# A change to a kernel

A Trainium2 kernel in raw Bass. Each change is traced through the code before it is run; then its result is given, and at the end why.

## The inputs

From the reference program:

~~~python
D_MODEL = 1024
BATCH = 1
SEQ = 256
DEPTH = 2
GRID_W = 64
CTX_LEN = 256
HEAD_DIM = 64
ATTN_SCALE = HEAD_DIM ** -0.5
BLOCK = 128
N_MIX_HEADS = D_MODEL // HEAD_DIM
A_HEADS = N_MIX_HEADS // 2
A_KV_HEADS = A_HEADS // 4
A_WINDOW = 128
B_HEADS = N_MIX_HEADS - A_HEADS
NA_KH_MAX = 8
NA_KW = 16
NA_QCOLS = 16
NA_KCOLS = 32
C_HEADS = D_MODEL // (2 * HEAD_DIM)
C_VDIM = 2 * HEAD_DIM
ROPE_THETA = 10000.0
ROPE_AXIS_DIM = HEAD_DIM // 2
FF_DIM = 256 * math.ceil(8 * D_MODEL / (3 * 256))
N_EXPERTS = 8
TOP_K = 2
EXPERT_FF = 7 * D_MODEL // 2
LN_EPS = 1e-5
N_EVEN = (DEPTH + 1) // 2
N_ODD = DEPTH // 2
DN_ALPHA = (2 * DEPTH) ** 0.25
DN_BETA = (8 * DEPTH) ** -0.25
MASK_VALUE = -1e30
A_Q = A_HEADS * HEAD_DIM
A_KV = A_KV_HEADS * HEAD_DIM
B_W = B_HEADS * HEAD_DIM
AB_SPLITS = [A_Q, A_Q + A_KV, A_Q + 2 * A_KV, A_Q + 2 * A_KV + B_W, A_Q + 2 * A_KV + 2 * B_W]
AB_IN = A_Q + 2 * A_KV + 3 * B_W
AB_OUT = A_Q + B_W
C_QK = C_HEADS * 2 * HEAD_DIM
~~~

The reference program's inputs, by name, type and shape:

~~~text
x: float32 [1, 256, 1024]
c: float32 [1, 1024]
ctx: float32 [1, 256, 1024]
c_ctx: float32 [1024]
w_mod: float32 [2, 1024, 6144]
b_mod: float32 [2, 6144]
ln_g: float32 [2, 2, 1024]
ln_b: float32 [2, 2, 1024]
w_in_ab: float32 [1, 1024, 2304]
w_out_ab: float32 [1, 1024, 1024]
sink_a: float32 [1, 8]
rpb_b: float32 [1, 8, 15, 31]
w_in_c: float32 [1, 1024, 3072]
w_out_c: float32 [1, 1024, 1024]
lam_c: float32 [1, 4, 64]
subln_c: float32 [1, 128]
w_ffn_up: float32 [1, 1024, 5632]
w_ffn_down: float32 [1, 2816, 1024]
w_router: float32 [1, 1024, 8]
w_exp_up: float32 [1, 8, 1024, 7168]
w_exp_down: float32 [1, 8, 3584, 1024]
~~~

## The kernel

This version passes the check below. Parts that the changes do not touch are left out, as marked.

~~~python
import math
from contextlib import ExitStack
import numpy as np
import concourse.bass as bass
from concourse import mybir
F32 = mybir.dt.float32
F32R = mybir.dt.float32r
U32 = mybir.dt.uint32
I32 = mybir.dt.int32
ALU = mybir.AluOpType
ACT = mybir.ActivationFunctionType
AX = mybir.AxisListType
P = 128
D = 1024
KT = D // P
SEQ = 256
CTX = 256
BLK = 4
TOK = BLK * P
DEPTH = 2
HD = 64
GRID_W = 64
ROWS = SEQ // GRID_W
# ... lines 24 to 34 left out
EFF = 3584
EFT = EFF // P
# ... lines 37 to 41 left out
CW = 2048
# ... lines 43 to 46 left out
LANE = 32
RING = 4
MRING = 8
DR = 2 * ROWS - 1
DC = 2 * NKW - 1
ZL = 2 * GRID_W - 1
C_ID, C_ROT, C_MA, C_MB, C_COS, C_SIN, C_IOTA = 0, 128, 256, 768, 832, 1088, 1344
C_ALL = 1352
NS = 3
BIG = 2 * P
SMALLS = NS * LANE
PARTS = SEQ // LANE
NC = NE * PARTS
# ... lines 60 to 96 left out
def item_constants():
# ... lines 98 to 102 left out
    cm[:, M_SUM:M_SUM + LANE] = np.tile(np.eye(LANE, dtype=np.float32), (P // LANE, 1))
# ... lines 104 to 121 left out
def trunk(nc, x, ctx_in, vecs, consts, item_consts, w_mod, ln_g, ln_b, w_in_ab, w_out_ab, sink_a, rpb, w_in_c,
          w_out_c, lam_c, subln, w_up, w_down, w_router, w_eup, w_edown, out):
    ctx = ExitStack()
    with ctx:
        base = 16512
        def sb(name, shape, dt, off):
            return nc.alloc_sbuf_tensor_at(name, shape, dt, offset=base + off)
        def sem(name):
            return ctx.enter_context(nc.semaphore(name))
        K = 1024
        X = sb("X", [P, BLK, D], F32, 0)
        HH = sb("HH", [P, KT, TOK], F32R, 16 * K)
        HL = sb("HL", [P, KT, TOK], F32R, 32 * K)
        ROWS_AT = sb("ROWS_AT", [P, KT, TOK], F32, 32 * K)
        RAW = sb("RAW", [P, RING, CW], F32, 48 * K)
        WH = sb("WH", [P, 2, CW], F32R, 80 * K)
        WL = sb("WL", [P, 2, CW], F32R, 96 * K)
        CN = sb("CN", [P, C_ALL], F32, 112 * K)
        o = 112 * K + 5440
        assert 4 * C_ALL <= 5440
        ZERO = sb("ZERO", [P, 512], F32, o); o += 2048
        VT = sb("VT", [P, 160], F32, o); o += 640
        ST = sb("ST", [P, KT, LANE], F32, o); o += 1024
# ... lines 145 to 150 left out
        R0 = 125 * K
        assert o <= R0, o
        F = sb("F", [P, KT, TOK], F32, R0)
        ROWS_PRE = sb("ROWS_PRE", [P, 2, 512], F32, R0 + 58 * K)
        RAWF = sb("RAWF", [P, 2, CW], F32, R0 + 16 * K)
        QT = sb("QT", [P, 8, TOK], F32, R0)
        KTT = sb("KTT", [P, 8, TOK], F32, R0 + 16 * K)
        V0 = sb("V0", [P, BLK, 640], F32, R0 + 32 * K)
        BIAS = sb("BIAS", [P, 2, B_HEADS, SEQ], F32, R0 + 42 * K)
        V1 = sb("V1", [P, BLK, D], F32, R0 + 32 * K)
# ... lines 161 to 165 left out
        OSB = sb("OSB", [P, D], F32, R0 + 78 * K)
        OSBX = sb("OSBX", [P, D], F32, R0 + 52 * K)
# ... lines 168 to 170 left out
        GT = sb("GT", [P, FT, TOK], F32, R0)
        GH = sb("GH", [P, 2, 4, TOK], F32R, R0 + 44 * K)
        GL = sb("GL", [P, 2, 4, TOK], F32R, 16 * K)
        T = sb("T", [P, 2, 512], F32, R0 + 60 * K)
        SUMH = sb("SUMH", [P, 2, 4, CTX], F32R, R0 + 44 * K)
        SUML = sb("SUML", [P, 2, 4, CTX], F32R, R0 + 52 * K)
        DIFH = sb("DIFH", [P, 4, CTX], F32R, R0 + 64 * K)
        DIFL = sb("DIFL", [P, 4, CTX], F32R, R0 + 68 * K)
        COMB = sb("COMB", [P, 512], F32, R0 + 80 * K)
        COMC = ZERO
        GATE = sb("GATE", [P, 2, D], F32, R0 + 64 * K)
        LNR = sb("LNR", [P, 2, D], F32, R0 + 72 * K)
        TMP = sb("TMP", [P, 512], F32, R0 + 80 * K)
        WR = sb("WR", [P, KT, LANE], F32, 113 * K)
        LSUM = sb("LSUM", [P, SEQ], F32, R0 + 48 * K)
        NST = EFT // 4
# ... lines 187 to 189 left out
        WITH2 = 4
        GATHERS = (3, 4)
        order = [(who, "u", st, kq) for st in range(NST) for who, kq in up_order]
        order += [(who, "d", st, 0) for st in range(NST) for who in (0, 1, "big", 2)]
# ... lines 194 to 200 stand in the diff
        THREES = 5
        order1 = [(0, "u", st, kq) for st in range(LEAD) for kq in range(4)]
        st0, j0 = SINGLE
        order1 += [(j0, "u", st0, 0), (j0, "u", st0, 1), ("big", "u", 0, 0), (j0, "u", st0, 2), (j0, "u", st0, 3)]
        for p, ((st0, j0), (st1, j1)) in enumerate(PAIRS[:THREES]):
            for (st, j), kqs, big in (((st0, j0), (0, 1), 0), ((st0, j0), (2, 3), None), ((st1, j1), (0,), 1),
                                      ((st1, j1), (1, 2), 2), ((st1, j1), (3,), None)):
                order1 += [(j, "u", st, kq) for kq in kqs]
                if big is not None:
                    order1.append(("big", "u", *divmod(1 + 3 * p + big, 4)))
        for n, ((st0, j0), (st1, j1)) in enumerate(PAIRS[THREES:]):
            st = 4 + n
            order1 += [(j0, "u", st0, 0), ("big", "u", st, 0), (j0, "u", st0, 1), ("big", "u", st, 1),
                       (j0, "u", st0, 2), (j0, "u", st0, 3), ("big", "u", st, 2), (j1, "u", st1, 0), (j1, "u", st1, 1),
                       (j1, "u", st1, 2), ("big", "u", st, 3), (j1, "u", st1, 3)]
        assert 1 + 3 * THREES == 4 * 4 and len(PAIRS) - THREES == NST - 4
        assert sorted(map(str, order1)) == sorted(map(str, order[:len(order1)]))
        order1 += order[len(order1):]
        CPI = len(order)
        BPI = 6 * NST
# ... lines 221 to 226 stand in the diff
        FS = sb("FS", [P, KT, NS * LANE], F32, 0)
        SEL = sb("SEL", [P, 2, NS * P], F32, 3 * K)
        GA = sb("GA", [P, EFT, BIG], F32, 16 * K)
        HE = sb("HE", [P, KT, BIG], F32R, 44 * K)
        LE = sb("LE", [P, KT, BIG], F32R, 52 * K)
        TH = sb("TH", [P, 2, 4, BIG], F32R, 44 * K)
        BH = sb("BH", [P, 2, CW], F32R, 60 * K)
        RAWA = sb("RAWA", [P, 4, CW], F32, 76 * K)
        RAWAL = sb("RAWAL", [P, 4, CW], F32R, 76 * K)
        GATE3 = sb("GATE3", [P, D], F32, R0 + 32 * K)
        TMP3 = sb("TMP3", [P, 512], F32, R0 + 36 * K)
        BACK = sb("BACK", [P, NS, 2 * P], F32, 112 * K + 512)
        BACKR = sb("BACKR", [P, NS, 2 * P], F32R, 112 * K + 512)
        YG = sb("YG", [P, NS - 1, 512], F32, 0)
        YLB = sb("YLB", [P, NS, 512], F32R, 32 * K)
# ... lines 242 to 250 stand in the diff
        GS = sb("GS", [P, NS, EFT, LANE], F32, R0 + 40 * K)
        o = R0 + 40 * K + 4 * NS * EFT * LANE
        MT = sb("MT", [P, 2, 512], F32, o); o += 4096
        AF = sb("AF", [P, 2, 512], F32, o); o += 4096
        TL = sb("TL", [P, 2, 4, BIG], F32R, 52 * K)
        SSIL = sb("SSIL", [P, NS, P], F32, o); o += 4 * NS * P
        assert o <= R0 + 60 * K
# ... lines 258 to 271 stand in the diff
            return FR0[:, k, :] if k < 4 else FR1[:, k - 4, :] if k < 6 else FR2[:, k - 6, :]
        TOKEN_PARTS = (((0, FR0),), ((4, FR1), (6, FR2)))
        MX = lambda g: SM[:, (g % 2) * 8:(g % 2) * 8 + 8]
        MM = lambda g: SM[:, 16 + (g % 2) * 4:20 + (g % 2) * 4]
# ... lines 276 to 298 left out
        POS = SR[:, 144:288].rearrange("p (b c) -> p b c", b=2)
# ... lines 300 to 308 left out
        def mod_row(u):
            if u < MOD_PRE:
                return ROWS_PRE[:, u, 0:256].rearrange("p (h q) -> p h q", h=2)
            return ROWS_AT[:, 4 + u % 2 * 2:6 + u % 2 * 2, TOK - P:TOK]
# ... lines 313 to 339 left out
        for st in range(FT // 2):
# ... lines 341 to 354 left out
        C_OUT1 = len(chunks)
# ... lines 356 to 361 left out
        for part in (("mod", 0), ("mod", 1), ("mod", 2), ("weight", 0), ("mod", 3), ("weight", 1),
                     ("mod", 4), ("mod", 5), ("mod", 6), ("mod", 7)):
            loads.append(part)
            m_next += part[0] == "mod"
# ... lines 366 to 371 left out
        assert m_next == MOD_UNITS * MQ
        early = [("weight", 0), ("weight", 1)]
        pos = {key: i for i, key in enumerate(key for key in loads if key not in early)}
        def raw(kind, c):
            if (kind, c) in early:
                return RAWF[:, c, :]
            return RAW[:, pos[kind, c] % RING, :]
        def landed(kind, c):
            if (kind, c) in early:
                return s_early[c], 16
            return s_landed[pos[kind, c] % RING], 16 * (pos[kind, c] // RING + 1)
        def kview(kind, t):
            k = {"s": 8, "m": 4, "h": 2}[kind]
            return t[:, 0:CW // 2 if kind == "h" else CW].rearrange("p (k n) -> p k n", k=k)
        def width(c):
            return CW // 2 if chunks[c][0] == "h" else CW
        s_const = sem("constants_landed")
        s_x = [sem(f"x_half_landed{half}") for half in range(2)]
        s_small = sem("small_inputs_landed")
        s_wr = sem("router_weights_landed")
# ... lines 392 to 398 stand in the diff
        s_lo = sem("weights_lo_ready")
        s_khalf = sem("first_contraction_half_used")
        s_fold = sem("norm_rows_folded")
        s_vt = sem("vectors_transposed")
# ... lines 403 to 488 left out
        s_ini = sem("expert_buffers_cleared")
# ... lines 490 to 622 left out
        def rope_tiles(l, i):
            if l == 0:
                tiles = {0: [(QT, 0), (QT, 1)], 1: [(QT, 2), (QT, 3)], 2: [(KTT, 0), (KTT, 1)]}.get(i, [])
                return [(2 * i + j, *t) for j, t in enumerate(tiles)]
            if i >= 8:
                return []
            return [(N_ROPE0 + 2 * i + j, QT if i < 4 else KTT, 2 * (i % 4) + j) for j in range(2)]
        N_ROPE0, N_ROPE = 6, 6 + 16
        def projection(l):
            every, lat = slice(0, TOK), slice(CTX, TOK)
            plan = []
            if l == 0:
                for i in range(2):
                    plan.append([(every, QT[:, 2 * i + j, :]) for j in range(2)])
                plan.append([(every, "keys of A")] + [(slice(P, 2 * P), V0[:, b, 0:P]) for b in range(BLK)])
                for i in range(2):
                    plan.append([(every, QT[:, 4 + 2 * i + j, :]) for j in range(2)])
# ... lines 640 to 642 left out
            else:
                for i in range(4):
                    plan.append([(slice(0, SEQ), QT[:, 2 * i + j, lat]) for j in range(2)])
# ... lines 646 to 650 left out
            return [(c0 + i, tiles) for i, tiles in enumerate(plan)]
        used = []
        t, kh_n, y_n = 0, 0, 0
        for l in range(2):
            for c, tiles in projection(l):
                t += len(tiles)
                kh_n += not tiles
                used.append((s_qps, t) if tiles else (s_khalf, kh_n))
            for nh in range(2):
                kh_n += 1
                y_n += len(ln_blocks(2 * l))
                used += [(s_khalf, kh_n), (s_yps, y_n)]
            if l == 0:
                used += [(s_up, 2), (s_up, 4)]
                used += [(s_prod, PROD * g + n) for g in range(FT // 2 - 1) for n in (5, 7)]
                used += [(s_dn, nh * (DU + 3) + u + 1 + 3 * (u == DU - 1)) for nh, u, _, _ in units]
        assert len(used) == C_MOE and t == NT0 + NT1
        block = ctx.enter_context(nc.Block())
        def ring_of(q, i):
# ... lines 670 to 693 stand in the diff
                q, ahead = q + CPI, 0
            else:
                ahead = 1
            if q in bigs:
                return s_bused, i * BPI + ((ahead - 1) * BPI + bigs.index(q) + 1)
            return s_sused, i * SPI + (ahead * SPI + smalls.index(q) + 1)
        def big_place(a, i):
            return (big_at1 if isinstance(i, int) else big_at)[a]
        def big_turn_bank(st, s):
            return 7 if (st, s) == (NST - 1, 1) else 6
        def unit_at(st, j, i):
            if isinstance(i, int) and st < LEAD:
                return UNITS1.index((st, j))
# ... lines 707 to 709 left out
        def small_used(who, what, st, h, i):
            if isinstance(i, int):
                return s_sused, i * SPI + (SPI + small_at1.index(order1.index((who, what, st, h))) + 1)
            return s_sused, i * SPI + (SPI + small_at.index(order.index((who, what, st, h))) + 1)
        def last_load(eng):
            eng.wait_ge(s_tab, 1)
            return eng.value_load(TAB[0:1, 0:1], min_val=1, max_val=NE - 1)
        @block.sync
        def _(sp):
            sp.dma_start(VR[:, :], vecs[0:112, :]).then_inc(s_const, 16)
            sp.dma_start(VRN[:, :], vecs[112:160, :]).then_inc(s_const, 16)
            sp.dma_start(CN[:, :], consts).then_inc(s_const, 16)
            def load_tokens(half):
                cols = slice(half * 512, (half + 1) * 512)
                for b in range(2):
                    sp.dma_start(X[:, b, cols], ctx_in[0, b * P:(b + 1) * P, cols]).then_inc(s_x[half], 16)
                    sp.dma_start(X[:, 2 + b, cols], x[0, b * P:(b + 1) * P, cols]).then_inc(s_x[half], 16)
            load_tokens(0)
            def load_mod(m):
                sp.dma_start(raw("mod", m), w_mod[m // MQ, m % MQ]).then_inc(landed("mod", m)[0], 16)
            order_of = {v: k for k, v in pos.items()}
            for what, c in loads:
                if (what, c) not in early and pos[what, c] >= RING:
                    before, cb = order_of[pos[what, c] - RING]
                    sp.wait_ge(s_lo if before == "weight" else s_modused, cb + 1)
                if what == "mod":
                    load_mod(c)
                else:
                    kind, src = chunks[c]
                    sp.dma_start(kview(kind, raw(what, c)), src).then_inc(landed(what, c)[0], 16)
                if (what, c) == ("weight", 1):
                    load_tokens(1)
# ... lines 742 to 748 stand in the diff
                    who, what, st, h = (order1 if isinstance(i, int) else order)[q]
                    if (what == "d") != (phase == "down"):
                        continue
                    if who not in e:
                        n = 3 if who == "big" else who
                        e[who] = sp.value_load(TAB[0:1, bass.ds(i + (TE + n * NI), 1)], min_val=0, max_val=NE - 1)
                    if not isinstance(i, int) or ring_of(q, i) >= MRING:
                        sp.wait_ge(*chunk_used(ring_before(q, i), i))
                    if what == "d":
                        src = w_edown[bass.ds(e[who], 1), h, st]
# ... lines 759 to 783 stand in the diff
                load_experts(i + 1, "up")
            load_experts(last_i, "down")
            sp.wait_ge(*chunk_used(2 - MRING, last_i + 1))
            sp.dma_start(LNR3[:, 0, :], ln_g[1, 1].partition_broadcast(P)).then_inc(s_lnr3, 16)
            sp.dma_start(LNR3[:, 1, :], ln_b[1, 1].partition_broadcast(P)).then_inc(s_lnr3, 16)
            for n, (b, half) in enumerate(((2, 0), (2, 1), (3, 0), (3, 1))):
                cols = slice(half * 512, (half + 1) * 512)
                sp.wait_ge(s_fin, n + 1)
                sp.dma_start(out[0, (b - 2) * P:(b - 1) * P, cols], X[:, b, cols]).then_inc(s_out, 16)
            sp.wait_ge(s_out, 64)
        @block.gpsimd
        def _(gp):
            gp.memset(ZP[:, :], 0.0).then_inc(s_zp, 1)
            gp.memset(ZERO[:, :], 0.0).then_inc(s_zero, 1)
            gp.memset(ST[:, :, 2:LANE], 0.0).then_inc(s_stz, 1)
            gp.dma_start(SINK[:, :], sink_a[0].partition_broadcast(P)).then_inc(s_small, 16)
            gp.dma_start(LAMP[:, :], lam_c[0].rearrange("a b -> (a b)").partition_broadcast(P)).then_inc(s_small, 16)
            gp.dma_start(SUBC[:, :], subln[0].rearrange("(p o) -> p o", o=1)).then_inc(s_small, 16)
            gp.wait_ge(s_zp, 1)
            for h in range(B_HEADS):
                gp.dma_start(ZP[h * DR:(h + 1) * DR, GRID_W - NKW:GRID_W - NKW + DC],
                             rpb[0, h, KH_MAX - ROWS:KH_MAX - ROWS + DR]).then_inc(s_zpl, 16)
            gp.wait_ge(s_zpl, 16 * B_HEADS)
            gp.wait_ge(s_modused, MQ * MOD_PRE)
            rows = ZP[:, 0:ZL]
            gp.dma_start(fbias, rows.unsqueeze(1).to_broadcast([B_HEADS * DR, GRID_W, ZL])).then_inc(s_fb, 16)
            gp.wait_ge(s_fb, 16)
            fb = fbias.rearrange("(h r) c z -> r h (c z)", h=B_HEADS)
            for r in range(ROWS):
                for kr in range(ROWS):
                    src = fb[kr - r + ROWS - 1][:, GRID_W - 1:GRID_W - 1 + GRID_W * (ZL - 1)]
                    src = src.rearrange("h (c y) -> c h y", y=ZL - 1)[:, :, 0:GRID_W]
                    p0 = (r % 2) * GRID_W
                    gp.dma_start(BIAS[p0:p0 + GRID_W, r // 2, :, kr * GRID_W:(kr + 1) * GRID_W], src)\
                        .then_inc(s_bl, 16)
            for p in range(3):
                if p % 2 == 0:
                    gp.wait_ge(s_otr, 16 if p == 0 else 20)
                else:
                    gp.wait_ge(s_ln, ln_before[p])
                gp.dma_start(LNR[:, 0, :], ln_g[p // 2, p % 2].partition_broadcast(P)).then_inc(s_lnr, 16)
                gp.dma_start(LNR[:, 1, :], ln_b[p // 2, p % 2].partition_broadcast(P)).then_inc(s_lnr, 16)
                if p == 2:
                    gp.dma_start(CM[:, :], item_consts).then_inc(s_cm, 16)
                    gp.memset(WR[:, :, :], 0.0).then_inc(s_wz, 1)
                    gp.wait_ge(s_wz, 1)
                    gp.dma_start(WR[:, :, 0:NE], w_router[0].rearrange("(k p) e -> p k e", p=P)).then_inc(s_wr, 16)
            gp.wait_ge(s_lnr, 96)
            gp.wait_ge(s_xh, ln_before[2] + 2)
# ... lines 833 to 840 stand in the diff
            def mm3(ps, ah, al, bh, bl, start, stop):
                mm(ps, ah, bh, start=start, stop=False)
                mm(ps, ah, bl, start=False, stop=False)
                return mm(ps, al, bh, start=False, stop=stop)
# ... lines 845 to 850 left out
            def mod_columns(u):
                pe.wait_ge(s_modrow, u + 1)
                bank, at = column_place(u)
                for h in range(2):
                    last = nc.tensor.transpose(PS[:, bank, at + h * P:at + (h + 1) * P], mod_row(u)[:, h, :], ident)
                last.then_inc(s_modcol, 1)
            def mod_chunk(m):
                u, q = divmod(m, MQ)
                bank, at = mod_place(u)
# ... lines 860 to 863 left out
                for k in range(2):
                    for j in range(4):
                        last = mm(PS[j * LANE:(j + 1) * LANE, bank, at:at + 256], ST[:, 2 * q + k, :], w[:, k, j, :],
# ... lines 867 to 925 left out
            def h_halves():
                for n, b in enumerate(ln_blocks(0)):
# ... lines 928 to 938 left out
                    for dt in range(KT):
                        bank, at = half_place(1, turn, dt)
# ... lines 941 to 944 left out
            def turn_latents(n):
# ... lines 946 to 950 left out
                for dt in range(KT):
                    bank, at = half_place(2, 0, dt)
# ... lines 953 to 956 left out
            def turn_context(part):
# ... lines 958 to 962 left out
                for dt in range(4 * part, 4 * part + 4):
                    bank, at = half_place(2, 1, dt)
# ... lines 965 to 1075 left out
            def attention0():
# ... lines 1077 to 1079 left out
                def scores(gi, b, g, units):
                    nk = n_keys(0, b)
                    for j in units:
# ... lines 1083 to 1085 left out
                        qt, half, kt = head_of(0, g, j)
# ... lines 1087 to 1136 left out
            def attention1():
                pe.wait_ge(s_qdr, NT0 + NT1)
                pe.wait_ge(s_rope, N_ROPE)
                def scores(i):
                    gi, (b, g) = NG0 + i, groups[1][i]
                    for j in range(4):
                        if i >= 1:
                            pe.wait_ge(s_exp, 4 * (gi - 1) + j + 1)
                        qt, half, kt = head_of(1, g, j)
# ... lines 1146 to 1350 left out
            def gather_small(dt):
                n = (NS - 1) * LANE
                for b in range(2):
                    last = mm(PS[:, 6, dt * n:(dt + 1) * n], X[:, 2 + b, dt * P:(dt + 1) * P],
                              SEL[:, b, LANE:SMALLS], start=(b == 0), stop=(b == 1))
                if dt == KT - 1:
                    last.then_inc(s_gat, 2)
            def gather(half):
                for dt in range(4 * half, 4 * half + 4):
                    at = dt % 4 * SMALLS
                    for b in range(2):
                        last = mm(PS[:, 2 + half, at:at + SMALLS], X[:, 2 + b, dt * P:(dt + 1) * P],
                                  SEL[:, b, 0:SMALLS], start=(b == 0), stop=(b == 1))
                last.then_inc(s_gat, 1)
            def scatter_split(bank, b, j, start, last_half=False):
                lo = YLB[:, j, :] if last_half else YLO[:, j, :] if j < 2 else YLX[:, :]
                at = BACKR[:, j, b * P:(b + 1) * P]
                mm(PS[:, bank, :], at, YSH[:, j, :], start=start, stop=False)
                return mm(PS[:, bank, :], at, lo, start=False, stop=(j == NS - 1))
# ... lines 1370 to 1380 left out
            def experts():
                def phases(i):
                    first = isinstance(i, int)
                    def big_up(st, kq):
                        a = 4 * st + kq
                        if st == 0 and kq % 2 == 0:
                            pe.wait_ge(s_he, i * 2 + (kq // 2 + 1))
# ... lines 1388 to 1393 left out
                        for g in range(2):
                            if kq == 0 and st >= 1:
                                pe.wait_ge(s_bmul if g else s_bsil, i * (2 * NST) + 2 * st)
                            if kq == 0 and st == 0 and g and not first:
                                pe.wait_ge(s_bsum, i * 4)
                            for k in range(2):
                                kt = kq * 2 + k
                                for s in range(2):
                                    sl = slice(s * P, (s + 1) * P)
                                    last = mm3(PS[:, 2 * g + s, :], HE[:, kt, sl], LE[:, kt, sl],
                                               wh[:, k, g, :], wl[:, k, g, :], kt == 0, kt == KT - 1)
                        last.then_inc(s_bused, 1)
                    def small_up(st, j, kq):
                        n = unit_at(st, j, i)
                        q = (order1 if first else order).index((j, "u", st, kq))
                        if kq == 0:
# ... lines 1410 to 1413 left out
                        if n == 0:
                            if first:
                                pe.wait_ge(s_gf0, kq + 1)
                            else:
                                pe.wait_ge(s_gev, i * 2 + (kq // 2 + 1))
# ... lines 1419 to 1430 stand in the diff
                        pe.wait_ge(s_sev, i * UPI + (n + 1))
                        if n >= 1:
                            pe.wait_ge(s_smul, i * UPI + n)
# ... lines 1434 to 1451 left out
                    def back_turn(part):
                        if part == 0:
# ... lines 1454 to 1457 left out
                        for m in range(4 * part, min(4 * part + 4, 2 * NS)):
# ... lines 1459 to 1477 left out
                    def small_down(nh, st, j, more):
                        q = order.index((j, "d", st, nh))
# ... lines 1480 to 1487 left out
                        pe.wait_ge(*expert_landed(q, i))
                        w = kview("m", expert_raw(q, i))
                        for k in range(4):
                            last = mm(PS[k * LANE:(k + 1) * LANE, 4 + j, :], GS[:, j, st * 4 + k, :], w[:, k, :],
                                      start=(st == 0), stop=(st == NST - 1))
                        last.then_inc(s_sused, 1)
                    def up_head():
                        for kq in range(4):
                            small_up(0, 0, kq)
# ... lines 1497 to 1565 left out
                    def up():
# ... lines 1567 to 1665 left out
        def _(act):
            fn = nc.scalar.activation
            done = [0]
            def split(upto):
                for c in range(done[0], min(upto, C_MOE)):
                    act.wait_ge(*landed("weight", c))
                    if c >= 2:
                        act.wait_ge(*used[c - 2])
# ... lines 1674 to 1678 left out
            def mod_row_out(u):
                bank, at = mod_place(u)
# ... lines 1681 to 1777 left out
            def attention1():
# ... lines 1779 to 1789 left out
                def squares(i):
                    q, g = i // 4, i % 4
                    act.wait_ge(s_osb, i + 1)
                    for h in range(2):
                        at = 2 * g + h
                        fn(TQ[:, :], osb1(q)[:, at * P:(at + 1) * P], ACT.Square,
                           accum_out=SS(q)[:, at:at + 1]).then_inc(s_sqa, 1)
# ... lines 1797 to 1842 left out
            def modulate(h, turn, dts):
                l, seg = h // 2, 3 * (h % 2)
                half, toks = half_tokens(h, turn)
                for dt in dts:
                    act.wait_ge(s_hps, h_before[h] + turn * KT + min(dt // 2 * 2 + 2, KT))
                    bank, at = half_place(h, turn, dt)
# ... lines 1849 to 1892 left out
            def product_hi(i):
                nh, u, nk, k0 = units[i]
                if i >= 2:
                    act.wait_ge(*used[C_DN + i - 2])
                act.wait_ge(s_mul, min(k0 + nk, FT))
                fn(down_hi(i)[:, 0:nk, :], GT[:, k0:k0 + nk, :], ACT.Copy).then_inc(s_gh, 1)
            def token_sum_hi(n):
# ... lines 1900 to 1902 left out
                dst, src = ((SUMH[:, 0], F[:, 4:8, CTX:TOK]), (DIFH[:, :, :], F[:, 0:4, CTX:TOK]),
                            (SUMH[:, 1], F[:, 0:4, 0:CTX]), (HH[:, 0:4, CTX:TOK], F[:, 4:8, 0:CTX]))[n]
                fn(dst, src, ACT.Copy).then_inc(s_shi, 1)
            def quarter_hi(n):
# ... lines 1907 to 1911 left out
                elif m in WEIGHT_SUMS:
                    act.wait_ge(s_wsum, 4 * g + WEIGHT_SUMS.index(m) + 1)
# ... lines 1914 to 1971 left out
            act.wait_ge(*used[C_MOE - 1])
            def gathered(i, half):
                act.wait_ge(s_gat, i * 2 + (half + 1))
                for dt in range(4 * half, 4 * half + 4):
                    at = dt % 4 * SMALLS
# ... lines 1977 to 1979 left out
            def tokens_hi(i, kh):
                if not isinstance(i, int):
                    act.wait_ge(s_bused, i * BPI + (kh - 1))
                elif kh == 1:
                    act.wait_ge(s_hfv, KT // 2)
                for k, src in TOKEN_PARTS[kh]:
                    n = src.shape[1]
                    last = fn(HE[:, k:k + n, :], src[:, :, :], ACT.Copy)
                last.then_inc(s_heh, 1)
            def out_hi(j, nh, i):
                if nh == 0:
                    act.wait_ge(s_back01, i + 1)
                act.wait_ge(*small_used(j, "d", NST - 1, nh, i))
# ... lines 1993 to 1996 left out
            for dt in range(KT):
                act.wait_ge(s_gfp, dt // 4 + 1)
                last = fn(FS[:, dt, 0:LANE], PS[:, dt // 4, dt % 4 * LANE:(dt % 4 + 1) * LANE], ACT.Identity,
# ... lines 2000 to 2002 left out
            def gathered_small():
                n = (NS - 1) * LANE
                act.wait_ge(s_gat, 2)
                for dt in range(KT):
                    last = fn(FS[:, dt, LANE:NS * LANE], PS[:, 6, dt * n:(dt + 1) * n], ACT.Identity,
                              bias=MODC[:, 1, 24 + dt, 0:1], scale=MODC[:, 1, 32 + dt, 0:1])
                last.then_inc(s_gev, 2)
            def phases(i):
                def big_hi(a):
                    act.wait_ge(*expert_landed(big_place(a, i), i))
                    if a >= 2 or not isinstance(i, int):
                        act.wait_ge(s_bused, i * BPI + (a - 1))
                    fn(BH[:, a % 2, :], expert_raw(big_place(a, i), i), ACT.Copy).then_inc(s_bhi, 1)
# ... lines 2016 to 2031 left out
                def small_copy(st, j):
                    n = unit_at(st, j, i)
                    act.wait_ge(*small_used(j, "u", st, 3, i))
# ... lines 2035 to 2042 left out
                def back_copy(part):
                    act.wait_ge(s_gtp, i * 2 + (part + 1))
                    n = 2 - part
                    fn(BACK[:, 2 * part:2 * part + n, :],
# ... lines 2047 to 2055 stand in the diff
                    gathered_small()
                    small_silu(2, 0)
                    big_hi(0)
                    small_copy(3, 0)
# ... lines 2060 to 2063 left out
                def up_pairs():
                    small_silu(LEAD - 1, 0)
                    big_hi(1)
                    small_copy(*SINGLE)
                    before = SINGLE
                    for p, ((st0, j0), (st1, j1)) in enumerate(PAIRS[:THREES]):
                        a = 1 + 3 * p
                        small_silu(*before)
# ... lines 2072 to 2090 left out
                        before = (st1, j1)
                    for p, (u0, u1) in enumerate(PAIRS[THREES:]):
                        a = 4 * (4 + p)
                        small_silu(*before)
# ... lines 2095 to 2103 left out
                        before = u1
                def up():
                    if isinstance(i, int):
# ... lines 2107 to 2171 left out
        def _(dve):
# ... lines 2173 to 2191 left out
            for l in range(DEPTH):
                for seg in (1, 4):
                    at = VT[:, l * 48 + seg * 8:l * 48 + seg * 8 + 8]
                    link(v.tensor_scalar(at, at, 1.0, None, ALU.add))
            def mod_columns(u):
                dve.wait_ge(s_modcol, u + 1)
                bank, at = column_place(u)
# ... lines 2199 to 2202 left out
                else:
                    l, seg = divmod(u, 6)
                    cols = MODC[:, l, seg * 8:seg * 8 + 8, :].rearrange("p (h j) s -> p h j s", h=2)
                    at = l * 48 + seg * 8
# ... lines 2207 to 2696 left out
            pos = POS[:, :, 0:NC].rearrange("p b (e t) -> p b e t", t=PARTS)
# ... lines 2698 to 2719 left out
            v.tensor_copy(TAB[:, TE:TE + n], PS[0:1, 3, 72:72 + n]).then_inc(s_tab, 1)
# ... lines 2721 to 2745 left out
            def tokens_lo(i, kh):
                dve.wait_ge(s_heh, i * 2 + (kh + 1))
                for k, src in TOKEN_PARTS[kh]:
                    n = src.shape[1]
                    last = v.tensor_tensor(LE[:, k:k + n, :], src[:, :, :], HE[:, k:k + n, :].bitcast(F32), ALU.subtract)
                last.then_inc(s_he, 1)
# ... lines 2752 to 2758 left out
            def add_back(part, bank, count):
                dve.wait_ge(s_sc2, count)
                v.tensor_tensor(ACC[part][:, :], ACC[part][:, :], PS[:, bank, :], ALU.add).then_inc(s_myd, 1)
# ... lines 2762 to 2784 left out
            def last_sums(i):
                gate = GATE3[:, 512:1024]
                e = slot_loads(i, TE, NE - 1, (NS,))[NS]
                def small_last(j):
                    dve.wait_ge(*small_used(j, "d", NST - 1, 1, i))
# ... lines 2790 to 2801 left out
                dve.wait_ge(*small_used(NS - 1, "d", NST - 1, 1, i))
# ... lines 2803 to 2813 left out
                for n in range(2):
                    xb = X[:, 2 + n, :]
                    link(v.scalar_tensor_tensor(xb, xb, MV[:, n, 0:1], LNR3[:, 0, :], ALU.subtract, ALU.mult))
                    dve.wait_ge(s_std, 11 + n)
                    link(v.reciprocal(RS[:, n:n + 1], SQ[:, n:n + 1]))
                    for h in range(2):
                        cols = slice(h * 512, (h + 1) * 512)
                        v.scalar_tensor_tensor(X[:, 2 + n, cols], X[:, 2 + n, cols], RS[:, n:n + 1], LNR3[:, 1, cols],
# ... lines 2822 to 2830 left out
            def phases(i):
                first = isinstance(i, int)
                def big_lo(a):
                    dve.wait_ge(s_bhi, i * BPI + (a + 1))
                    v.tensor_tensor(expert_low(big_place(a, i), i), expert_raw(big_place(a, i), i), BH[:, a % 2, :].bitcast(F32),
# ... lines 2836 to 2850 left out
                    v.tensor_tensor(GS[:, j, 4 * st:4 * st + 4, :].rearrange("p (a h) t -> p h a t", h=2),
                                    PS[:, 7, 0:256].rearrange("p (h a t) -> p h a t", h=2, a=4)[:, :, 2:4, :],
                                    SSIL[:, j, :].rearrange("p (h a t) -> p h a t", h=2, a=2),
                                    ALU.mult).then_inc(s_smul, 1)
# ... lines 2855 to 2865 stand in the diff
                    big_lo(1)
                    before = SINGLE
                    for p, ((st0, j0), (st1, j1)) in enumerate(PAIRS[:THREES]):
                        a = 1 + 3 * p
                        small_product(*before)
# ... lines 2871 to 2880 left out
                        before = (st1, j1)
                    for p, (u0, u1) in enumerate(PAIRS[THREES:]):
                        a = 4 * (4 + p)
                        small_product(*before)
# ... lines 2885 to 2891 left out
                        big_product(4 + p)
                        before = u1
                    small_product(*before)
                def up():
# ... lines 2896 to 2901 stand in the diff
                            small_product(st - 1, 2)
                        big_lo(4 * st + 1)
                        if st == 0:
                            dve.wait_ge(s_bsum, i * 4)
# ... lines 2906 to 2919 left out
                def down(more):
# ... lines 2921 to 2945 left out
                    if more:
                        half_lo(0, 1, i)
                        half_lo(1, 1, i)
                        tokens_lo(i + 1, 0)
                        phases(i + 1)[2](0)
                        big_sum(1, i)
                        tokens_lo(i + 1, 1)
                        half_lo(2, 1, i)
                return up, down, big_lo
# ... lines 2955 to 2963 left out
def in_chunks(w, axes):
    w = w.transpose(axes)
    return np.ascontiguousarray(w).reshape(*w.shape[:-2], CW)
# ... lines 2967 to 2994 left out
~~~

## The check

Each version is built for the chip and then run in the instruction-level simulator with its race detector on. The run must end, and the outputs must be finite and agree with the reference within bounds. A version can fail by a data race, a semaphore race, a deadlock, NaN or inf, wrong values, a read of memory that it has not written, or a refusal by the build. The simulator fills memory that was never written with NaN and refuses most reads of bytes that still belong to an earlier tile.

## Change 1, to the kernel above

~~~diff
--- before.py
+++ after.py
@@ -194,7 +194,6 @@
         order += [(who, "d", st, 1) for st in range(NST) for who in (0, "big", 1, 2)[:4 if st < WITH2 else 3]]
         order += [(2, "d", st, 1) for st in range(WITH2, NST)]
         LEAD = 4
-        aside = (0, 1, 2, 3, 12, 13, 14, 15)
         UNITS1 = [(st, 0) for st in range(LEAD)] + [(st, j) for st in range(LEAD) for j in (1, 2)]
         SINGLE, *PAIRS = UNITS1[LEAD:] + [(st, j) for st in range(LEAD, NST) for j in range(NS)]
         PAIRS = [PAIRS[n:n + 2] for n in range(0, len(PAIRS), 2)]
@@ -221,6 +220,9 @@
         SPI = CPI - BPI
         big_at = [q for q, o in enumerate(order) if o[0] == "big"]
         small_at = [q for q, o in enumerate(order) if o[0] != "big"]
+        late = [order1.index((0, "u", LEAD, kq)) for kq in range(2)]
+        statics = [*range(4 * LEAD), *late]
+        aside = (4, 5, 6, 7, 8, 13, 14, 15, *late)
         big_at1 = [q for q, o in enumerate(order1) if o[0] == "big"]
         small_at1 = [q for q, o in enumerate(order1) if o[0] != "big"]
         assert CPI % MRING == 0 and len(big_at) == BPI
@@ -242,9 +244,8 @@
         FR0 = sb("FR0", [P, 4, SEQ], F32, R0 + 36 * K)
         FR1 = sb("FR1", [P, 2, SEQ], F32, 6 * K)
         FR2 = sb("FR2", [P, 2, SEQ], F32, 112 * K + 512 + NS * 2 * P * 4 + 2048)
-        ASIDE = [sb(f"ASIDE{n}", [P, CW], F32, at) for n, at in
-                 enumerate((48 * K, 56 * K, 64 * K, 16 * K,
-                            R0 + 40 * K + 4 * NS * EFT * LANE, 24 * K, 32 * K, R0 + 72 * K))]
+        HHW = sb("HHW", [P, KT, TOK], F32, 16 * K)
+        HLW = sb("HLW", [P, KT, TOK], F32, 32 * K)
         RAWB = sb("RAWB", [P, MRING - 4, CW], F32, R0)
         RAWBL = sb("RAWBL", [P, MRING - 4, CW], F32R, R0)
         LNR3 = sb("LNR3", [P, 2, D], F32, R0 + 16 * K)
@@ -258,14 +259,18 @@
         CM = sb("CM", [P, CM_ALL], F32, R0 + 60 * K)
         o = R0 + 60 * K + 4 * CM_ALL + (-4 * CM_ALL) % 32
         SR = sb("SR", [P, 368], F32, o); o += 4 * 368
-        TAB = sb("TAB", [1, 96], I32, o); o += 4 * 96
+        TAB = sb("TAB", [1, 96], I32, 112 * K + 5440 + 2048 + 640)
         SST = sb("SST", [P, 3, 256], F32, o)
         YLX = sb("YLX", [P, 512], F32R, o); o += 3072
+        LATE = [sb(f"LATE{n}", [P, 8, 256], F32, o + n * 4 * CW) for n in range(2)]
+        assert o + 8 * CW <= R0 + 82624 + 2048
         YLO = sb("YLO", [P, NS - 1, 512], F32R, o)
         o += 4096
         YS = sb("YS", [P, NS, 512], F32, o)
         YSH = sb("YSH", [P, NS, 512], F32R, o); o += 6144
         assert o <= R0 + 82624, o - R0
+        ASIDE = [sb(f"ASIDE{n}", [P, 8, 256], F32, at) for n, at in
+                 enumerate((48 * K, 56 * K, 64 * K, R0 + 40 * K + 4 * NS * EFT * LANE))]
         o = 112 * K + 512 + NS * 2 * P * 4
         ACC = [sb(f"ACC{i}", [P, 512], F32, at) for i, at in enumerate((108 * K, 110 * K, R0 + 82624, o))]
         def expert_tokens(k):
@@ -392,7 +397,7 @@
         s_landed = [sem(f"raw_landed{i}") for i in range(RING)]
         s_early = [sem(f"first_weights_landed{i}") for i in range(2)]
         s_mland = [sem(f"expert_raw_landed{i}") for i in range(MRING)]
-        s_aside = s_landed[0:3] + [sem(f"first_expert_aside_landed{n}") for n in range(3, len(aside))]
+        s_aside = s_landed + s_early + [sem(f"first_expert_aside_landed{n}") for n in range(RING + 2, len(aside))]
         s_stz = sem("silu_c_pad_zeroed")
         s_modused = sem("mod_chunk_used")
         s_hi = sem("weights_hi_ready")
@@ -670,24 +675,32 @@
             if isinstance(i, int):
                 return q - sum(at < q for at in aside)
             return q - len(aside)
+        static_place = {0: QT[:, :, 0:CTX], 1: QT[:, :, CTX:TOK], 4: HLW[:, :, 0:CTX], 5: HLW[:, :, CTX:TOK],
+                        6: ASIDE[0][:, :, :], 7: ASIDE[1][:, :, :], 8: ASIDE[2][:, :, :],
+                        13: HHW[:, :, 0:CTX], 14: HHW[:, :, CTX:TOK], 15: ASIDE[3][:, :, :],
+                        late[0]: LATE[0][:, :, :], late[1]: LATE[1][:, :, :]}
         def expert_raw(q, i):
-            if isinstance(i, int) and q in aside:
-                return ASIDE[aside.index(q)][:, :]
             slot = ring_of(q, i) % MRING
             return RAWB[:, slot, :] if slot < 4 else RAWA[:, slot - 4, :]
+        def up_columns(q, i):
+            if isinstance(i, int) and q in static_place:
+                return static_place[q]
+            return expert_raw(q, i).rearrange("p (c n) -> p c n", c=8)
         def expert_low(q, i):
             slot = ring_of(q, i) % MRING
             return RAWBL[:, slot, :] if slot < 4 else RAWAL[:, slot - 4, :]
         def expert_landed(q, i):
             if isinstance(i, int) and q in aside:
                 n = aside.index(q)
-                return s_aside[n], 16 + (16 * len(range(n, len(pos), RING)) if n < 3 else 0)
+                before = len(range(n, len(pos), RING)) if n < RING else 1 if n < RING + 2 else 0
+                return s_aside[n], 16 * before + 16
             r = ring_of(q, i)
             return s_mland[r % MRING], i * (16 * CPI // MRING) + 16 * (r // MRING + 1)
         def ring_before(q, i):
             if not isinstance(i, int):
                 return q - MRING
-            return [n for n in range(CPI) if n not in aside][ring_of(q, i) - MRING]
+            before = [n for n in range(CPI) if n not in aside][ring_of(q, i) - MRING]
+            return 1 if before == 0 else before
         def chunk_used(q, i):
             bigs, smalls = (big_at1, small_at1) if isinstance(i, int) else (big_at, small_at)
             if q < 0:
@@ -742,7 +755,8 @@
             def load_static(q):
                 who, what, st, kq = order1[q]
                 assert (who, what) == (0, "u") and (q in aside or ring_of(q, 0) < MRING)
-                sp.dma_start(expert_raw(q, 0), w_eup[0, st, kq]).then_inc(expert_landed(q, 0)[0], 16)
+                src = w_eup[0, st, kq].rearrange("p (c n) -> p c n", c=8)
+                sp.dma_start(up_columns(q, 0), src).then_inc(expert_landed(q, 0)[0], 16)
             def load_experts(i, phase, qs=range(CPI)):
                 e = {}
                 for q in qs:
@@ -759,25 +773,29 @@
                     else:
                         src = w_eup[bass.ds(e[who], 1), st, h]
                     sp.dma_start(expert_raw(q, i), src.rearrange("e p n -> p (e n)")).then_inc(expert_landed(q, i)[0], 16)
+            sp.wait_ge(*used[C_OUT1 - 1])
+            for q in (0, 4, 13):
+                load_static(q)
             sp.wait_ge(s_sc, 4 * (NG0 + NG1))
-            for q in (4, 5, 6, 7):
+            for q in (1, 2, 3):
                 load_static(q)
             for c in range(C_OUT1, C_MOE):
                 slot = pos["weight", c] % RING
                 if slot < 3:
                     sp.wait_ge(s_lo, c + 1)
-                    load_static(slot)
+                    load_static(6 + slot)
                 if c == C_OUT1 + 1:
                     sp.wait_ge(s_otp, 4)
-                    load_static(12)
+                    load_static(15)
             sp.wait_ge(s_lo, C_MOE)
             sp.wait_ge(*used[C_MOE - 1])
-            for q in (3, 8, 9, 10, 11, 13, 14):
+            for q in (5, 9, 10, 11, 12, 14):
                 load_static(q)
             sp.wait_ge(s_ln, ln_before[3])
-            load_static(15)
+            for q in late:
+                load_static(q)
             sp.wait_ge(s_tab, 1)
-            load_experts(0, "up", range(4 * LEAD, CPI))
+            load_experts(0, "up", [q for q in range(CPI) if q not in statics])
             last_i = last_load(sp)
             with sp.Fori(0, last_i) as i:
                 load_experts(i, "down")
@@ -833,8 +851,11 @@
             gp.wait_ge(s_hps, h_before[3] + 4)
             gp.tensor_tensor(X[:, 3, :], X[:, 3, :], LNR[:, 0, :], ALU.mult).then_inc(s_gpx, 1)
             gp.wait_ge(s_sel, 1)
-            for part in range(4):
+            gp.wait_ge(*small_used(0, "u", LEAD - 1, 3, 0))
+            for part in (0, 1, 3):
                 gp.memset(ACC[part][:, :], 0.0).then_inc(s_ini, 1)
+            gp.wait_ge(*small_used(0, "u", LEAD, 1, 0))
+            gp.memset(ACC[2][:, :], 0.0).then_inc(s_ini, 1)
         @block.tensor
         def _(pe):
             mm = nc.tensor.matmul
@@ -1419,12 +1440,12 @@
                         if first and n == UNITS1.index((0, 1)) and kq == 0:
                             pe.wait_ge(s_gev, 2)
                         pe.wait_ge(*expert_landed(q, i))
-                        w = expert_raw(q, i).rearrange("p (k a n) -> p k a n", k=2, a=4)
+                        w = up_columns(q, i)
                         for k in range(2):
                             kt = 2 * kq + k
                             for a in range(4):
                                 last = mm(PS[a * LANE:(a + 1) * LANE, sum_bank(n), 0:256],
-                                          FS[:, kt, j * LANE:(j + 1) * LANE], w[:, k, a, :],
+                                          FS[:, kt, j * LANE:(j + 1) * LANE], w[:, 4 * k + a, :],
                                           start=(kt == 0), stop=(kt == KT - 1))
                         last.then_inc(s_sused, 1)
                     def small_turn(n):
@@ -2047,9 +2068,9 @@
                        PS[:, 6, 0:n * 2 * P].rearrange("p (n q) -> p n q", n=n), ACT.Copy).then_inc(s_gtc, 1)
                 def up_head():
                     small_copy(0, 0)
-                    tokens_hi(i, 0)
                     small_copy(1, 0)
                     small_silu(0, 0)
+                    tokens_hi(i, 0)
                     tokens_hi(i, 1)
                     small_copy(2, 0)
                     small_silu(1, 0)
@@ -2855,11 +2876,10 @@
                 def up_head():
                     small_product(0, 0)
                     tokens_lo(i, 0)
+                    tokens_lo(i, 1)
                     small_product(1, 0)
-                    tokens_lo(i, 1)
                     small_product(2, 0)
                     big_lo(0)
-                    dve.wait_ge(s_ini, 4)
                     select_weighted(i)
                 def up_pairs():
                     small_product(LEAD - 1, 0)
@@ -2896,6 +2916,7 @@
                     if first:
                         up_head()
                         up_pairs()
+                        dve.wait_ge(s_ini, 4)
                         return
                     for st in range(NST):
                         if st >= 1:
~~~

### Trace

1. Hunks in order.
 - `aside` becomes ten entries, `(4, 5, 6, 7, 8, 13, 14, 15, *late)`; `statics` is new.
 - Eight contiguous ASIDE tensors become HHW, HLW, four ASIDE and two LATE; TAB moves onto old ST bytes.
 - `s_aside` becomes `s_landed` (4), `s_early` (2) and new semaphores.
 - `static_place` and `up_columns` are added; `expert_landed` and `ring_before` change.
 - SP issues its static loads earlier and in another order.
 - GpSimd clears ACC behind waits on used chunks.
 - PE reads `up_columns`; ACT and DVE reorder `tokens_hi` and `tokens_lo`; the `s_ini` wait moves to the end of the first up phase.

2. Ring arithmetic. For i = 0 the non-aside positions start 0, 1, 2, 3, 9, 10, 11, 12, so `ring_of` gives 0 to 7. All pass `ring_of(q, 0) < MRING` in `load_static`. Later q give q-10. In the loop `q - len(aside)` is also q-10, and the next trip's q=0 has r=-10: slot 6, count `16*(-2+1)` plus the trip term. As CPI is a multiple of 8, the numbering continues without a gap.

3. Are chunks 0 and 1 safe in QT? Each takes one column half of R0..R0+16K, which is RAWB slots 0 and 1 together. The first reuse of slot 0 (ring 8) must wait for both. `return 1 if before == 0 else before` makes it wait for chunk 1, and PE uses 0 before 1. Closed by that line.

4. Do HE and LE land on unread statics? HE is 44K..52K, LE 52K..60K; HLW (4, 5) ends at 48K, ASIDE0 (6) is 48K..56K, ASIDE1 (7) 56K..64K. `tokens_hi(i, 0)` now follows `small_copy(1, 0)`, which waits for `small_used(0, "u", 1, 3)`, chunk 7. Everything through 7 is read by then; LE follows `s_heh`. BH at 60K..76K is first filled by `big_hi(0)`. The printed order places it after `small_silu(2, 0)`, and chunk 8 is used before `small_copy(2, 0)` passes. Closed.

5. Does the DVE/ACT reorder deadlock? ACT: copy 0, copy 1, silu 0, `tokens_hi` 0 and 1. DVE: product 0, `tokens_lo` 0 and 1, product 1. PE's later work needs `s_smul` of product 0, which DVE does first and which needs only silu 0. No cycle shows in these lines.

6. ACC clears. ACC2 at R0+82624 meets the end of LATE1 (the assert allows an end up to R0+82624+2048). It is cleared after `small_used(0, "u", LEAD, 1, 0)`, the second late chunk. The others wait for chunk 15. DVE waits `s_ini` for 4 after `up_pairs`, before any down-phase add. Closed.

7. Shapes: `up_columns` is `[P, 8, 256]` and PE reads `w[:, 4 * k + a, :]`; old index (k, a) flattens to 4k+a. The DMA source is split into the same 8 by 256. The partition stays dim 0. Equal.

8. Semaphores of the static loads. `aside.index(4)` is 0, so chunk 4 increments `s_landed[0]`, with target `16 * before + 16`, `before` being all RAW ring uses of slot 0. Is the last slot-0 weight already landed and waited for when chunk 4 is issued?
 - The issue is `sp.wait_ge(*used[C_OUT1 - 1])`, then `for q in (0, 4, 13): load_static(q)`.
 - `used[C_OUT1 - 1]` is `(s_qps, t)` or `s_khalf` for the last layer-1 projection chunk: PE's use of chunk C_OUT1-1.
 - Chunks C_OUT1..C_MOE-1 are four: `used` gains two entries for each of two `nh`. They are the tail of the ring, so one is in RAW slot 0, its DMA already issued, with no wait on its landing in SP.
 - ACT's split waits `landed("weight", c)`, for that chunk `16 * (pos // RING + 1)` on `s_landed[0]`, and first `used[c - 2]`. For c = C_OUT1+1 and up, that comes at or after the use SP waited for; for c = C_OUT1, only after `used[C_OUT1 - 2]`. No printed line puts the landed wait before chunk 4's issue.
 - Thus two DMAs are in flight on one semaphore: the last slot-0 weight (to 16·before) and chunk 4 (to 16·before+16).

9. Does queue order save it? Both DMAs are issued from SP. The Trainium skill's DMA page says completion is not FIFO per issuing engine. It warns that when two DMAs in flight share a semaphore, the later one's early engine completions can fill the earlier one's count. So ACT's wait for the out-projection weight can be met by chunk 4's increments while part of RAW slot 0 is stale. In the old code `s_landed[slot]` was used only after `sp.wait_ge(s_lo, c + 1)` for that very slot's chunk. That protection is gone for chunk 4.

10. The same mismatch in the loop: `load_static(6 + slot)` after slot 0's `s_lo` issues chunk 6, whose index is 2, so `s_landed[2]`; slot 1 issues chunk 7 on `s_landed[3]`. Those semaphores belong to other RAW slots, whose chunk may be later than c. Whether it is depends on C_OUT1's slot, from left-out counts. Chunk 5 (`s_landed[1]`) is loaded after `s_lo` reaches C_MOE, and 8 and 13 use `s_early`, long waited for. These are sound.

11. The end of the kernel, unchanged: `sp.wait_ge(*chunk_used(2 - MRING, last_i + 1))` guards LNR3 at R0+16K, 8 KiB, exactly RAWB slot 2. With eight asides, position CPI-6 was in slot (CPI-14)%8 = 2. With ten, CPI-6 is in slot (CPI-16)%8 = 0, and slot 2 holds CPI-4. From the `order` lines CPI-6 is (0,"d",6,1), CPI-5 is big, CPI-4 is (1,"d",6,1) and the last three are j=2. So LNR3's DMA waits only for (0,"d",6,1), and may overwrite slot 2 before PE reads (1,"d",6,1), or even before that chunk lands. That is a data race as well.

12. Weighing. Two faults stand. The shared `s_landed[0]` comes first, around layer-1 attention: chunk 4's increments are unordered with the wait for the last slot-0 weight. The LNR3 overwrite of slot 2 comes at the very end and would be a data race, the second choice. The forecast is a failure by a semaphore race on `s_landed`.

Verdict before the run: it fails with a semaphore race (chance of passing: 4 in 100).

### Result

The version failed with a semaphore race.

~~~text
SemaphoreRace: Activation (I-15141) waits for semaphore $108 raw_landed3 >= 432, which can be met by SP (I-371) (incremented it to 432) and also by SP (I-383) (incremented it to 448): on hardware the wait may pass after either.
~~~

## Trying a fix

Step 10 found it: chunk 7 borrows raw_landed3. SP (I-371) loads the last slot-3 weight, 27 × 16 = 432; SP (I-383) raises it to 448 after slot 1's s_lo. Matching statics to retired slots cures this and step 8's chunk 4; step 11's LNR3 offset is mended.

~~~diff
--- before.py
+++ after.py
@@ -223,5 +223,5 @@
         late = [order1.index((0, "u", LEAD, kq)) for kq in range(2)]
         statics = [*range(4 * LEAD), *late]
-        aside = (4, 5, 6, 7, 8, 13, 14, 15, *late)
+        aside = (6, 7, 8, 5, 4, 13, 14, 15, *late)
         big_at1 = [q for q, o in enumerate(order1) if o[0] == "big"]
         small_at1 = [q for q, o in enumerate(order1) if o[0] != "big"]
@@ -802,5 +802,5 @@
                 load_experts(i + 1, "up")
             load_experts(last_i, "down")
-            sp.wait_ge(*chunk_used(2 - MRING, last_i + 1))
+            sp.wait_ge(*chunk_used(4 - MRING, last_i + 1))
             sp.dma_start(LNR3[:, 0, :], ln_g[1, 1].partition_broadcast(P)).then_inc(s_lnr3, 16)
             sp.dma_start(LNR3[:, 1, :], ln_b[1, 1].partition_broadcast(P)).then_inc(s_lnr3, 16)
~~~

Chunks 6, 7 and 8 then increment the semaphores of slots 0, 1 and 2 after those slots' own s_lo waits; chunk 5 takes slot 3 after C_MOE, and chunks 4 and 13 take the long-retired early pair. Ring numbers, buffers and semaphore count stay the same. LNR3 waits for position CPI - 4, the last in RAWB slot 2, and nothing before it needs LNR3. The remaining risk is another overlap in left-out lines. Chance of passing: 80 in 100.

The patched version passed the check.

The run confirms that the patched version passes in the simulator; it was not run on a chip. The reordered `aside` cures the semaphore fault by real ordering, without an added wait. The `LNR3` edit, `chunk_used(4 - MRING, last_i + 1)`, was not tested alone, and it holds that load back to a later use than before. No part of the change is given up, and no further place to mend shows in the printed lines.

## Why change 1 failed

The rule is in the Trainium skill's DMA page: two DMAs in flight on one semaphore can fill each other's count. Where the wait counts a DMA's increments, as here, a later increment that it does not count is safe only if it is ordered after the wait or after the increments that the wait counted. A chip could therefore read a partly stale slot. Before the change, `load_static(slot)` followed `s_lo` of that same slot, and the asides past the third had semaphores of their own.

The trace in hindsight. The forecast was right about the kind of failure. Step 12 put "The shared `s_landed[0]` comes first" with chunk 4, while the message bears out the mismatch of step 10, which that step left open as depending on left-out counts.

Step 8 is false where it says that ACT waits for `used[c - 2]` first: the printed `split` waits for `landed("weight", c)` and only then for `used[c - 2]`, so each landed wait comes one chunk earlier than the step puts it. Its doubt stands, because `used[C_OUT1 - 1]` is still not shown to follow that wait.

Step 2 is false in "Later q give q-10": from 16 up to `late[0]`, `ring_of` gives q-8, as only eight asides lie below; q-9 between the two late chunks; q-10 only after `late[1]`.

Step 11's second fault recounts correctly, and the patched version waits for CPI-4, the last chunk in slot 2. Its failure alone was not run, and whether chunk 4 raced as well is not shown.

To carry over. When loads are given borrowed DMA semaphores by list position, check for each one that its increment is ordered after the last earlier wait on that same semaphore, or after the increments which that wait counts. A wait on a neighbouring slot gives that order only if it implies one of the two. When the count of loads outside a ring changes, recount which slot the final buffer reuse frees.
